# A change to a kernel

A Trainium2 kernel in raw Bass. Each change is traced through the code before it is run; then its result is given, and at the end why.

## The inputs

From the reference program:

~~~python
D_MODEL = 1024
BATCH = 1
SEQ = 256
DEPTH = 2
N_META = 16
N_A_LAYERS = DEPTH // 2
N_B_LAYERS = DEPTH - N_A_LAYERS
N_HEADS = 8
HEAD_DIM = D_MODEL // N_HEADS
N_KV_HEADS = 2
GROUP = N_HEADS // N_KV_HEADS
ROPE_THETA = 500000.0
IDX_HEADS = 4
IDX_DIM = 64
INDEX_TOPK = 256
Q_BLOCK = 128
PEER_HEADS = 8
PEER_QUERY_DIM = 256
PEER_HALF = PEER_QUERY_DIM // 2
N_KEYS = 128
N_EXPERTS = N_KEYS * N_KEYS
PEER_TOPK = 16
PEER_CHUNK = 128
RMS_EPS = 1e-6
A_Q = N_HEADS * HEAD_DIM
A_K = N_KV_HEADS * HEAD_DIM
A_V = N_KV_HEADS * HEAD_DIM
A_QI = IDX_HEADS * IDX_DIM
A_KI = IDX_DIM
A_WI = IDX_HEADS
A_COLS = A_Q + A_K + A_V + A_QI + A_KI + A_WI
A_SPLITS = [A_Q, A_Q + A_K, A_Q + A_K + A_V, A_Q + A_K + A_V + A_QI, A_Q + A_K + A_V + A_QI + A_KI]
kernel_name = "yoco_dsa_stickbreak_peer_meta"
_drawn_inputs = setup_inputs
def setup_inputs(seed: int = 0) -> dict:
    key = jax.random.key(seed)
    ks = jax.random.split(key, 20)
    f32 = jnp.float32
    hd = N_HEADS * HEAD_DIM
    def nrm(k, shape, scale):
        return jax.random.normal(k, shape, f32) * scale
    def gain(k, shape):
        return 1.0 + 0.02 * jax.random.normal(k, shape, f32)
    return {
        "x": nrm(ks[0], (BATCH, SEQ, D_MODEL), 1.0),
        "meta_tokens": nrm(ks[1], (N_META, D_MODEL), 1.0),
        "a_norm": gain(ks[2], (N_A_LAYERS, D_MODEL)),
        "a_w_in": nrm(ks[3], (N_A_LAYERS, D_MODEL, A_COLS), D_MODEL ** -0.5),
        "a_q_norm": gain(ks[4], (N_A_LAYERS, HEAD_DIM)),
        "a_k_norm": gain(ks[5], (N_A_LAYERS, HEAD_DIM)),
        "a_w_o": nrm(ks[6], (N_A_LAYERS, hd, D_MODEL), hd ** -0.5),
        "kv_norm": gain(ks[7], (D_MODEL,)),
        "kv_w": nrm(ks[8], (D_MODEL, 2 * N_KV_HEADS * HEAD_DIM), D_MODEL ** -0.5),
        "b_norm": gain(ks[9], (N_B_LAYERS, D_MODEL)),
        "b_w_q": nrm(ks[10], (N_B_LAYERS, D_MODEL, hd), D_MODEL ** -0.5),
        "b_w_o": nrm(ks[11], (N_B_LAYERS, hd, D_MODEL), hd ** -0.5),
        "ffn_norm": gain(ks[12], (DEPTH, D_MODEL)),
        "peer_w_q": nrm(ks[13], (DEPTH, D_MODEL, PEER_HEADS * PEER_QUERY_DIM), D_MODEL ** -0.5),
        "peer_subkeys": nrm(ks[14], (DEPTH, 2, N_KEYS, PEER_HALF), PEER_HALF ** -0.5),
        "peer_u": nrm(ks[15], (DEPTH, N_EXPERTS, D_MODEL), D_MODEL ** -0.5),
        "peer_v": nrm(ks[16], (DEPTH, N_EXPERTS, D_MODEL), 0.1),
    }
def setup_inputs(seed=0):
    import zlib
    import numpy as np
    out = dict(_drawn_inputs(seed))
    spreads = {}
    factors = {'a_q_norm': 8.0, 'a_k_norm': 8.0, 'kv_norm': 4.544, 'b_norm': 8.0, 'ffn_norm': 5.525}
    for name, (base, spread) in spreads.items():
        noise = np.random.default_rng([zlib.crc32(name.encode()), seed]).standard_normal(out[name].shape)
        drawn = base * np.exp(spread * noise) if base else spread * noise
        out[name] = __import__('jax').numpy.asarray(drawn.astype(out[name].dtype))
    for name, factor in factors.items():
        out[name] = (out[name] * factor).astype(out[name].dtype)
    return out
~~~

## The kernel

This version passes the check below. Parts that the changes do not touch are left out, as marked.

~~~python
from contextlib import ExitStack
import concourse.bass as bass
from concourse import mybir
F32 = mybir.dt.float32
U32 = mybir.dt.uint32
ALU = mybir.AluOpType
ACT = mybir.ActivationFunctionType
AX = mybir.AxisListType
P = 128
D = 1024
KC = D // P
META = 16
TILES = 3
NT = [META, P, P]
OFF = [0, META, META + P]
T = META + 2 * P
KEYS = [META, META + P, T]
# ... lines 18 to 21 left out
TOPK = 64
# ... lines 23 to 26 left out
SEL = 16
# ... lines 28 to 31 left out
NEG = -1.0e30
# ... lines 33 to 39 left out
XC = META + P
class Chain:
    def __init__(self, eng, sem):
        self.eng, self.sem, self.n = eng, sem, 0
# ... lines 44 to 48 left out
    def do(self, ins):
        self.mark(ins)
        self.need()
def build(nc, x, meta, a_norm, a_w_in, a_q_norm, a_k_norm, a_w_o, kv_norm, kv_w, b_norm, b_w_q, b_w_o,
          ffn_norm, peer_w_q, peer_subkeys, peer_u, peer_v, rope, out):
    u_rows = peer_u.rearrange("l e d -> (l e) d")
    v_rows = peer_v.rearrange("l e d -> (l e) d")
    with ExitStack() as ctx:
        def sb(name, cols, dt=F32, rows=P):
            return ctx.enter_context(nc.sbuf_tensor(name, [rows, cols], dt))
        def sem(name):
            return ctx.enter_context(nc.semaphore(name))
# ... lines 61 to 69 left out
        hx = hx_t[:, :].rearrange("p (i d) -> p i d", d=D)
        x1_t = sb("x_norm_T", KC * XC)
        xT = x1_t[:, :].rearrange("p (c n) -> p c n", n=XC)
# ... lines 73 to 82 left out
        dg_t = sb("diagonals", 16 * P)
# ... lines 84 to 92 left out
        q_t = [sb("q_T0", HEADS * META), sb("q_T1", HEADS * P), sb("q_T2", HEADS * P)]
# ... lines 94 to 97 left out
        o_t = [sb("heads_T0", HEADS * META), sb("heads_T", HEADS * P)]
        oT = [a[:, :].rearrange("p (h n) -> p h n", h=HEADS) for a in o_t]
        oT = [oT[0], oT[1], oT[1]]
        PJ = {1: s_t[:, 0:1920], 0: xr_t[:, 0:1920], 2: re_t[:, 256:2176]}
        PJ = {(i, part): a for i, a in PJ.items() for part in ("x", "k", "qa", "qb")}
        PJ[0, "q"], PJ[2, "q"], PJ[2, "k"] = xr_t[:, 0:Q_COLS], xr_t[:, 2 * D:2 * D + Q_COLS], s_t[:, D:D + 1280]
        PJ = {k: a.rearrange("p (b d) -> p b d", d=P) for k, a in PJ.items()}
# ... lines 105 to 117 left out
        BIAS0 = sb("bias_T0", META)
# ... lines 119 to 123 left out
        g_rows = xr_t[:, 2560:2688]
        gcol = sb("gain_columns", 40)
        sk_rows = xr_t[:, 2048:2560].rearrange("p (m d) -> p m d", d=P)
        skT_t = sb("subkeys_T", 4 * P)
        skT = skT_t[:, :].rearrange("p (m k) -> p m k", k=P)
        ident = sb("ident", P)
        ones = sb("ones", 1)
        iota16 = sb("iota16", SEL)
        XS = sb("select_tokens", P)
        XSEL = sb("tokens_of_rows", META)
# ... lines 134 to 140 left out
        pick = sb("pick", SEL, U32)
# ... lines 142 to 147 left out
        GE = sb("gate_exp", SEL)
# ... lines 149 to 161 left out
        m8 = sb("max8", 8)
        s_x = [sem(f"s_x{i}") for i in range(TILES)]
        s_small = sem("s_small")
        s_rope = sem("s_rope")
        s_win = [sem(f"s_win{c}") for c in range(8)]
        s_wb = [sem(f"s_wb{k}") for k in range(WB)]
        s_wbu = sem("s_wbu")
        s_wqu = sem("s_wqu")
        s_h0 = sem("s_h0")
        s_h0s = sem("s_h0s")
        s_h0S = sem("s_h0S")
# ... lines 173 to 178 stand in the diff
        s_ssq = sem("s_ssq")
        s_ms = sem("s_ms")
        s_root = sem("s_root")
        s_rstd = sem("s_rstd")
        s_xh = sem("s_xh")
        s_xhT = sem("s_xhT")
        s_xT = sem("s_xT")
        s_proj = sem("s_proj")
        s_pj = sem("s_pj")
        s_pjd = sem("s_pjd")
        s_hms = sem("s_hms")
# ... lines 190 to 232 left out
        PARTS = {p: n + 1 for n, p in enumerate(((1, "x"), (0, "x"), (0, "k"), (1, "k"), (1, "qa"), (1, "qb"),
                                                 (2, "x"), (2, "k"), (2, "q"), (0, "q")))}
        EVICTED = {p: n + 1 for n, p in enumerate(((1, "x"), (0, "x"), (1, "qa"), (1, "qb"), (2, "x"), (2, "q"), (0, "q")))}
        COPIED = {0: 1, 1: 2, 2: 3}
        NORMED = {p: n + 1 for n, p in enumerate(((0, "k"), (1, "k"), (1, "qa"), (1, "qb"), (2, "k"), (2, "q"), (0, "q")))}
        INDEXED = {1: 1, 0: 2, 2: 3}
        TURNED = {p: n + 1 for n, p in enumerate(("x", "k", (1, "qa"), (1, "qb"), (2, "x"), (2, "k"), (2, "q"), (0, "q")))}
        WITH_Q = {(1, "qa"): 1, (1, "qb"): 2, (2, "q"): 3, (0, "q"): 4}
# ... lines 241 to 245 left out
                 [("a_wo", m) for m in range(8)] + [("pq0", m) for m in range(16)] + \
                 ([("kv", m) for m in range(4)] + [("b_wq", m) for m in range(8)] +
                  [("b_wo", m) for m in range(8)] + [("pq1", m) for m in range(16)]) * 2
        EVENTS = {}
        for _l, _i in ((0, 1), (0, 2), (1, 1), (1, 2)):
            for _k, _m in ((("pq", 4),) if _l == 0 else (("kv", 2), ("bq", 2), ("pq", 4))):
                for _q in range(_m):
                    EVENTS[_l, _i, _k, _q] = len(EVENTS)
        SCORES = {}
        for _l, _i, _n in ((0, 1, 4), (0, 2, 4), (0, 0, 1), (1, 1, 4), (1, 2, 4)):
            for _q in range(_n):
# ... lines 257 to 263 stand in the diff
        def pv_bank(l, i, g):
            return 4 if (l, i) == (0, 1) else 3
        def logit_banks(l, i, g):
            n, keys = NT[i], KEYS[i]
            if (l, i) == (0, 1):
                return bank[:n, 2 - 2 * g:4 - 2 * g, :].rearrange("p b (t k) -> p (b t) k", k=256)[:, :, :keys]
            return bank[:n, 0:4, :keys]
        def weights_at(l, i, g):
            return XH[:, :].rearrange("p (j m) -> p j m", m=512) if (l, i, g) == (0, 1, 1) else PT
        def logits_at(l, i, g):
            return R4 if (l, i, g) == (0, 1, 1) else L
        PTD = {(0, 1): 0, (0, 2): 2, (1, 1): 4, (1, 2): 6}
        FIN = {(0, 1): 1, (0, 0): 2, (0, 2): 3, (1, 1): 4, (1, 2): 5}
        HEAD_RANGE = {"q": (0, 8), "qa": (0, 4), "qb": (4, 8), "k": (8, 10)}
        def first_block(l, i, kind):
            at = {"wo": 0, "pq": 8} if l == 0 else {"kv": 0, "bq": 4, "wo": 12, "pq": 20}
# ... lines 280 to 285 left out
        for _m in range(1, NG):
            for _p in range(ROUTE_STEPS):
                _at = (15 if _m == 2 else max(16 * (_m - 1) - 3, 0)) + _p
                ROUTE_AT.setdefault(divmod(_at, 16), []).append((_m, _p))
        ENDS = {7: (0, 1), 8: (0, 0), 16: (0, 2), 24: (1, 1), 32: (1, 2)}
        def half_work(l, i, g, slots):
            return [(k, name, l, i, g) for k, name in zip(slots, ("logits", "soft_a", "soft_b", "turn", "turned", "pv"))] + \
                ([(slots[2] + 1, "soft_c", l, i, g), (slots[2] + 2, "soft_d", l, i, g)] if l else [])
        def norm_work(k, kind, i):
            return [(k, "norm", kind, i), (k + 1, "xhT", kind, i), (k + 2, "xT", kind, i)]
        def blocks_work(name, what, blocks, slots):
# ... lines 297 to 303 stand in the diff
                     (17, "qk_a", 0, "q"), (17, "qk", 0, "q"), (19, "qk_b", 0, "q"), (20, "qkT", 0, "q"), (20, "qk_out", 0, "q")] +
                    blocks_work("pq", (0, 1), range(8, 12), (15, 17, 19, 21)) + [(23, "scores", 0, 1, 2)] +
                    half_work(0, 0, 0, (24, 24, 24, 25, 25, 26)) + half_work(0, 0, 1, (27, 27, 27, 28, 28, 29)) +
                    blocks_work("pq", (0, 1), range(12, 16), (24, 26, 28, 29)) + [(30, "scores", 0, 1, 3)] +
                    half_work(0, 2, 0, (31, 31, 33, 35, 37, 38)) + half_work(0, 2, 1, (40, 40, 42, 44, 46, 47)) +
                    blocks_work(*wo, range(0, 4), (48, 51, 53, 56)) + [(58, "res", 0, 2, 0)] +
                    blocks_work(*wo, range(4, 8), (59, 61, 64, 67)) + [(69, "res", 0, 2, 1)] +
                    norm_work(70, "f0", 0) + [(71, "xrow0"), (72, "xrow", 0, 0)] +
                    norm_work(72, "f0", 2) + [(74, "xrow", 0, 2)] +
                    blocks_work(*pq, range(16), (75, 77, 79, 81, 83, 84, 86, 88, 90, 92, 94, 96, 98, 100, 102, 104)) +
                    [(84, "scores", 0, 2, 0), (91, "scores", 0, 2, 1), (98, "scores", 0, 2, 2), (106, "scores", 0, 2, 3),
                     (106, "scores", 0, 0, 0)])
        def attention_b(i):
            wo, pq = ("wo", (1, i)), ("pq", (1, i))
            return ((norm_work(18, "b", 0) if i == 1 else []) + norm_work(20 if i == 1 else 19, "b", i) +
# ... lines 319 to 324 left out
                    blocks_work(*pq, range(16), (92, 94, 95, 97, 98, 100, 101, 103, 104, 106, 107, 109, 110, 112, 113, 115)) +
                    [(99, "scores", 1, i, 0), (105, "scores", 1, i, 1), (111, "scores", 1, i, 2), (117, "scores", 1, i, 3)])
        work = {}
        for first, steps in ((0, attention_a()), (9, attention_b(1)), (17, attention_b(2))):
            for slot, *what in steps:
                work.setdefault(GROUPS[first + slot // 16], []).append((slot % 16, *what))
        def gaps(steps, n, slot):
            for k, name, *what in work.get(GROUPS[n], ()):
                if k == slot and name in steps:
                    steps[name](*what)
        block = ctx.enter_context(nc.Block())
# ... lines 336 to 352 stand in the diff
                    sp.dma_start(qg[:, :], a_q_norm.broadcast_to([P, P])).then_inc(s_rope, 16)
                    sp.dma_start(kg[:, :], a_k_norm.broadcast_to([P, P])).then_inc(s_rope, 16)
                if part == "k":
                    sp.dma_start(hx[:, 2, :], x[0, P:2 * P, :]).then_inc(s_x[2], 16)
            sp.dma_start(grow[:, :], ffn_norm[0:1].broadcast_to([P, D])).then_inc(s_grow, 16)
            rows = {"a_wo": a_w_o[0], "b_wo": b_w_o[0], "pq0": peer_w_q[0], "pq1": peer_w_q[1], "kv": kv_w,
                    "b_wq": b_w_q[0]}
            rows = {k: w.rearrange("(c p) n -> p c n", p=P) for k, w in rows.items()}
            for b, (kind, m) in enumerate(STREAM):
                if b >= WB:
                    sp.wait_ge(s_wbu, b - WB + 1)
                if b == STEPS[1, 1]:
                    sp.wait_ge(s_xr, 3)
                    sp.dma_start(grow[:, :], ffn_norm[1:2].broadcast_to([P, D])).then_inc(s_grow, 16)
                at, cols = 2 * (m % 4), 512 * (m // 4)
                if STEPS[0, 1] + 8 <= b < STEPS[0, 1] + 12:
                    at, cols = 4 * (m % 2), 256 * (m // 2)
                    sp.dma_start(wb1[:, b % WB, :, :], rows[kind][:, at:at + 4, cols:cols + 256]).then_inc(s_wb[b % WB], 16)
                else:
                    sp.dma_start(wb[:, b % WB, :, :], rows[kind][:, at:at + 2, cols:cols + 512]).then_inc(s_wb[b % WB], 16)
            for i in (1, 2):
                sp.wait_ge(s_fin, FIN[1, i])
                sp.dma_start(out[0, (i - 1) * P:i * P, :], hx[:, i, :]).then_inc(s_out, 16)
            sp.wait_ge(s_out, 32)
# ... lines 377 to 392 stand in the diff
                               base=P + META, pattern=[[-1, T + 1]], channel_multiplier=1)
            pool.affine_select(out=BIAS0[:META, :], in_=BIAS0[:META, :], compare_op=ALU.is_ge,
                               fill=NEG, base=0, pattern=[[-1, META]], channel_multiplier=1).then_inc(s_const, 1)
            for h in range(HEADS):
                c.do(pool.affine_select(out=XSEL[:, :], in_=XSEL[:, :], compare_op=ALU.not_equal, fill=1.0,
                                        base=-META * h, pattern=[[-1, META]], channel_multiplier=1))
            pool.sem_inc(s_const, 1)
            def gather(table, ids, k, slot):
                pool.indirect_dma_start(
                    out=ring[:, slot, :], out_offset=None, in_=table,
                    in_offset=bass.IndirectOffsetOnAxis(ap=ids[:, k:k + 1], axis=0)).then_inc(s_ld[slot], 16)
# ... lines 404 to 426 left out
        def _(act):
            c = Chain(act, s_actc)
            A = act.activation
            def norm(kind, i):
# ... lines 431 to 435 left out
                if kind == "a":
                    act.wait_ge(s_x[i], 16)
                elif kind == "b":
                    act.wait_ge(s_fin, FIN[0, i])
                else:
                    act.wait_ge(s_res, WO_CHUNK[0 if kind == "f0" else 1, i or 2] + 2)
                A(XH[:n, :], hx[:n, i, :], ACT.Square, accum_out=SSQ[:n, k:k + 1]).then_inc(s_ssq, 1)
                act.wait_ge(s_ms, k + 1)
                A(RT[:n, k:k + 1], MS[:n, k:k + 1], ACT.Sqrt).then_inc(s_root, 1)
                act.wait_ge(s_rstd, k + 1)
                A(XH[:n, :], hx[:n, i, :], ACT.Copy, scale=RS[:n, k:k + 1]).then_inc(s_xh, 1)
            def project(i, part):
                n, b, pj = NT[i], PBANK[i, part], PJ[i, part]
                act.wait_ge(s_proj, PARTS[i, part])
                if part == "q":
                    src, own = bank[:n, b:b + 2, :].rearrange("p b (h d) -> p (b h) d", d=P), hs if i else hs0
                    A(pj[:n, 0:8, :], src, ACT.Copy)
                    for h in range(8):
                        ins = A(JUNKQ[:n, h, :], src[:, h, :], ACT.Square, accum_out=own[:n, h:h + 1])
                elif part == "k":
                    A(pj[:n, 8:10, :], bank[:n, b, 0:256].rearrange("p (h d) -> p h d", d=P), ACT.Copy)
                    A(V[:n, i, :], bank[:n, b, 256:512], ACT.Copy).then_inc(s_pjd, 1)
                    return
                elif part != "x":
                    h0 = HEAD_RANGE[part][0]
                    A(pj[:n, h0:h0 + 4, :], bank[:n, b, :].rearrange("p (h d) -> p h d", d=P), ACT.Copy)
                    for h in range(4):
                        ins = A(JUNK[:n, h0 + h, :], bank[:n, b, P * h:P * h + P], ACT.Square, accum_out=hs[:n, h0 + h:h0 + h + 1])
                elif i == 0:
                    ins = A(pj[:n, 14, 0:64], bank[:n, b, 0:64], ACT.Copy)
                else:
                    A(pj[:n, 12:15, :].rearrange("p b d -> p (b d)")[:, 0:320], bank[:n, b, 0:320], ACT.Copy)
                    ins = A(WI[:n, i, :], bank[:n, b, 320:324], ACT.Copy)
                ins.then_inc(s_pj, 1)
            def qk(i, part):
# ... lines 471 to 473 left out
                A(own[:n, 20 + h0:20 + h1], own[:n, h0:h1], ACT.Sqrt).then_inc(s_hroot, 1)
            def qk_out(i, part):
                n, (h0, h1) = NT[i], HEAD_RANGE[part]
                act.wait_ge(s_qkT, TURNED[i, part])
                if part in ("qa", "qb"):
                    src = bank[:, 4 if part == "qa" else 5, :].rearrange("p (h n) -> p h n", n=n)
# ... lines 480 to 483 left out
            def select(i):
# ... lines 485 to 492 left out
            def soft(l, i, g):
# ... lines 494 to 499 left out
                else:
                    c.do(A(E4[:n, :, :keys], E4[:n, :, :keys], ACT.Exp, scale=-1.0))
                    A(E4[:n, :, :keys], E4[:n, :, :keys], ACT.Ln, bias=1.0).then_inc(s_e2, 1)
            def soft_d(l, i, g):
# ... lines 504 to 506 left out
            def turned(l, i, g):
# ... lines 508 to 510 left out
                if (l, i, g) == (0, 1, 0):
                    A(weights_at(l, i, g)[:META, 0, :GROUP * n], bank[:META, turn_bank(l, i, g, 0), :GROUP * n], ACT.Copy).then_inc(s_PTd, 1)
# ... lines 513 to 517 left out
            def pq(l, i, m):
                if m % 4 < 3:
                    return
                q, e, se = m // 4, EVENTS[l, i, "pq", m // 4], SCORES[l, i, m // 4]
                w = XC if (l, i) == (0, 2) else P
                b = 2 + 2 * (e % 2)
                act.wait_ge(s_wbu, first_block(l, i, "pq") + m + 1)
                if se:
                    act.wait_ge(s_s, se - 1)
                if (l, i, q) == (0, 1, 0):
                    A(QT[:, 0, 2:4, 0:P], bank[:, b + 1, 0:2 * P].rearrange("p (m n) -> p m n", n=P), ACT.Copy).then_inc(s_ev, 1)
                    return
                src = bank[:, b:b + 2, 0:2 * w].rearrange("p b (m n) -> p b m n", n=w)
                if w == XC:
                    A(QM[:, :, :].rearrange("p c (h t) -> p h c t", t=META)[:, 2 * q:2 * q + 2], src[:, :, :, 0:META], ACT.Copy)
                A(QT[:, q % 2, :, 0:w].rearrange("p (b m) n -> p b m n", b=2), src, ACT.Copy).then_inc(s_ev, 1)
# ... lines 534 to 549 left out
            def first_head():
                act.wait_ge(s_wbu, first_block(0, 1, "pq") + 2)
# ... lines 552 to 555 left out
            def kv(i, m):
                if m < 3:
                    return
                e = EVENTS[1, i, "kv", 0]
                act.wait_ge(s_wbu, first_block(1, i, "kv") + 4)
                a, w = (0, META + P) if i == 1 else (META + P, P)
                A(kT[:, :, a:a + w], bank[:, 2:4, :w], ACT.Copy).then_inc(s_ev, 1)
                if i == 1:
                    A(V[:META, 0, :], bank[:META, 5, 0:256], ACT.Copy)
                A(V[:, i, :], bank[:, 4, 0:256], ACT.Copy).then_inc(s_ev, 1)
            def bq(i, m):
                if m % 4 < 3:
                    return
                e = EVENTS[1, i, "bq", m // 4]
                act.wait_ge(s_wbu, first_block(1, i, "bq") + m + 1)
# ... lines 571 to 577 stand in the diff
            project(0, "x")
            norm("a", 2)
            qk(0, "k")
            select(1)
            qk(1, "k")
            project(1, "qa")
            qk(1, "qa")
            project(1, "qb")
            qk_out(1, "qa")
            qk(1, "qb")
            A(GE[:, 0:1], ones[:, 0:1], ACT.Exp)
            project(2, "x")
            qk_out(1, "qb")
# ... lines 591 to 596 left out
            select(2)
            norm("f0", 1)
            def gate_exp(m):
                act.wait_ge(s_best, m + 1)
                A(GE[:, :], best[:, :], ACT.Exp, bias=nb0[:, :], accum_out=GS[:, 0:1]).then_inc(s_gexp, 1)
# ... lines 602 to 606 left out
                A(GL[:, a], DOT[n % 2][:, a], ACT.Gelu).then_inc(s_gelu, 1)
            def diagonals(n, half):
                act.wait_ge(s_act, 2 * n + half + 1)
                w, own = (P, ident) if GROUPS[n][1] else (META, XSEL)
                for k in range(8 * half, 8 * half + 8):
                    if n and k % 4 == 0:
                        act.wait_ge(s_vused, 16 * (n - 1) + k + 4)
                    A(DG[:, k, :w], own[:, :], ACT.Copy, scale=AV[n % 2][:, k:k + 1]).then_inc(s_DG, 1)
            first_head()
            pq(0, 1, 3)
            project(2, "k")
# ... lines 618 to 623 stand in the diff
                if n == NG:
                    diagonals(n - 1, 1)
                    break
                for k in range(16):
                    if k == 8:
                        gelu(n, 0)
                    if k == 11:
                        diagonals(n, 0)
                    if n and k == 3:
                        diagonals(n - 1, 1)
                    gaps(gap, n, k)
# ... lines 635 to 638 left out
        def _(dve):
# ... lines 640 to 645 left out
            def inverse_root(dst, ms, root, tmp):
                c.do(dve.reciprocal(dst, root))
                c.do(tt(tmp, ms, dst, ALU.mult))
                c.do(tt(tmp, tmp, dst, ALU.mult))
                c.do(ts(tmp, tmp, -0.5, 1.5, ALU.mult, ALU.add))
                return tt(dst, dst, tmp, ALU.mult)
            def norm(kind, i):
# ... lines 653 to 657 left out
            def xt(kind, i):
                k, n = NORM[kind, i], NT[i]
                o = META if i else 0
                if kind == "a":
                    outs = [("a", xT if i == 1 else xT2)]
                elif kind == "b":
                    outs = [("kv", xT2)] + ([("b", xT)] if i else [])
                else:
                    outs = [(kind, xT)]
# ... lines 667 to 682 left out
            def rotate(view, i, hd, at, heads, tmp=TMP):
# ... lines 684 to 692 left out
                c.do(tt(t[3], a, sin, ALU.mult))
# ... lines 694 to 700 left out
            def index(i):
                n, pj, a = NT[i], PJ[i, "x"], 0 if i else 4
                dve.wait_ge(s_pj, EVICTED[i, "x"])
                heads = pj[:n, 12:15, :].rearrange("p b (t d) -> p (b t) d", d=64)
                c.do(rotate(heads[:, a:5, :], i, 8, 32, 5 - a, TMPX))
                dve.tensor_copy(pj[:n, 14, 64:128], pj[:n, 14, 0:64]).then_inc(s_ix, 1)
            def qk(i, part, half=0):
                n, p, pj = NT[i], NORMED[i, part], PJ[i, part]
# ... lines 709 to 712 left out
                else:
                    dve.wait_ge(s_pj, EVICTED[i, part])
                qk = pj[:n, h0:h1, :]
# ... lines 716 to 724 left out
                if part == "k":
                    sq = TMP[:n, :heads * P].rearrange("p (h d) -> p h d", d=P)
                    c.do(tt(sq, qk, qk, ALU.mult))
                    c.do(dve.reduce_sum(ms, sq, AX.X))
# ... lines 729 to 731 left out
                c.do(inverse_root(rs, ms, rt, tmp))
                c.do(tt(qk, qk, rs.unsqueeze(2).broadcast_to([n, heads, P]), ALU.mult))
                gain = kg if part == "k" else qg
                c.do(tt(qk, qk, gain[:n, :].unsqueeze(1).broadcast_to([n, heads, P]), ALU.mult))
                rotate(qk, i, 16, 0, heads).then_inc(s_roped, 1)
            def qk_a(i, part):
                qk(i, part, 1)
            def qk_b(i, part):
                qk(i, part, 2)
            def index_out(i):
# ... lines 742 to 744 left out
                if i == 1:
                    dve.tensor_copy(kiT[:, 0:META], bank[:, b, 384:400])
                dve.tensor_copy(kiT[:, OFF[i]:OFF[i] + P], bank[:, b, 256:384]).then_inc(s_qkd, 1)
            def k_out(i):
                dve.wait_ge(s_qkT, TURNED["k" if i == 1 else (2, "k")])
                b = 3 if i == 1 else 0
                if i == 1:
                    dve.tensor_copy(kT[:, :, 0:META], bank[:, b, 256:288].rearrange("p (h n) -> p h n", n=META))
                dve.tensor_copy(kT[:, :, OFF[i]:OFF[i] + P], bank[:, b, 0:256].rearrange("p (h n) -> p h n", n=P)).then_inc(s_qkd, 1)
            def later(i, strict):
                a = P + META - OFF[i] + strict
                return LATER[:NT[i], a:a + KEYS[i]]
            def select(i, rounds=range(TOPK // 8)):
                n, keys = NT[i], KEYS[i]
                if rounds[0] == 0:
                    dve.wait_ge(s_relu, i)
                    c.do(ts(SC[:n, :keys], R4[:n, 0, :keys], WI[:n, i, 0:1], None, ALU.mult))
                    for h in range(1, IDX_HEADS):
                        c.do(stt(SC[:n, :keys], R4[:n, h, :keys], WI[:n, i, h:h + 1], SC[:n, :keys], ALU.mult, ALU.add))
                    c.do(tt(SC[:n, :keys], SC[:n, :keys], later(i, 0), ALU.min))
                for r in rounds:
                    src, dst = (SC, WK) if r % 2 == 0 else (WK, SC)
                    c.do(dve.max(m8[:n, :], src[:n, :keys]))
                    c.do(dve.match_replace(dst[:n, :keys], m8[:n, :], src[:n, :keys], TAKEN))
                if rounds[-1] == TOPK // 8 - 1:
                    c.do(ts(BIAS[:n, :keys], SC[:n, :keys], TAKEN_BELOW, NEG, ALU.is_gt, ALU.mult))
                    c.do(tt(BIAS[:n, :keys], BIAS[:n, :keys], later(i, 0), ALU.min))
# ... lines 772 to 779 left out
            def soft_a(l, i, g):
# ... lines 781 to 784 left out
                if l == 0:
# ... lines 786 to 789 left out
                    c.do(dve.reduce_max(red[:n, r:r + 4], z, AX.X))
# ... lines 791 to 795 left out
            def soft_b(l, i, g):
# ... lines 797 to 800 left out
                if l == 0:
                    c.do(dve.reduce_sum(red[:n, r + 4:r + 8], z, AX.X))
                    c.do(dve.reciprocal(red[:n, r + 8:r + 12], red[:n, r + 4:r + 8]))
# ... lines 804 to 806 left out
                c.do(stt(e, z, 0.0, e, ALU.max, ALU.add))
                mask = later(i, 1).unsqueeze(1).broadcast_to([n, GROUP, keys])
                c.mark(stt(e, mask, 0.0, e, ALU.is_gt, ALU.mult))
            def soft_c(l, i, g):
                n, keys = NT[i], KEYS[i]
                c.need()
                for h in range(GROUP):
                    ins = dve.tensor_tensor_scan(C4[:n, h, 0:keys][:, ::-1], ones[:n, :].broadcast_to([n, keys]),
                                                 E4[:n, h, 0:keys][:, ::-1], 0.0, ALU.mult, ALU.add)
                c.mark(ins)
            def soft_d(l, i, g):
                n, keys = NT[i], KEYS[i]
                z, cs = logits_at(l, i, g)[:n, :, :keys], C4[:n, :, :keys]
                mask = later(i, 1).unsqueeze(1).broadcast_to([n, GROUP, keys])
                c.need()
                c.do(tt(z, z, cs, ALU.subtract))
                tt(z, z, mask, ALU.min).then_inc(s_e3, 1)
            def res(l, i, m):
                q = WO_CHUNK[l, i] + m
                dve.wait_ge(s_wo, q + 1)
                d = slice(512 * m, 512 * m + 512)
# ... lines 828 to 834 stand in the diff
                norm("a", i)
                xt("a", i)
            dve.wait_ge(s_rope, 64)
            index(1)
            index(0)
            norm("a", 2)
# ... lines 841 to 846 stand in the diff
            xt("a", 2)
            qk(1, "qa")
            k_out(1)
            qk(1, "qb")
            for g in range(2):
                soft_a(0, 1, g)
                soft_b(0, 1, g)
            index(2)
            turned(0, 1, 1)
            index_out(2)
            select(2, range(0, 4))
            res(0, 1, 0)
            res(0, 1, 1)
            xt("f0", 1)
            norm("f0", 1)
            xrow(0, 1)
            def route(m, p):
# ... lines 864 to 892 left out
                elif p == 4:
                    c.do(dve.max(best[:, 0:8], cand[:, :]))
                    dve.max_index(pick[:, 0:8], best[:, 0:8], cand[:, :])
                    c.mark(dve.match_replace(cand2[:, :], best[:, 0:8], cand[:, :], TAKEN))
                elif p == 5:
                    c.do(dve.max(best[:, 8:16], cand2[:, :]))
                    dve.max_index(pick[:, 8:16], best[:, 8:16], cand2[:, :])
                    ts(nb0[:, :], best[:, 0:1], -1.0, None, ALU.mult).then_inc(s_best, 1)
                elif p == 6:
                    dve.wait_ge(s_best, m + 1)
                    ts(pick_a[:, 0:16], pick[:, :], 4, None, ALU.logical_shift_right)
                    ts(pick_a[:, 16:32], pick[:, :], 15, None, ALU.bitwise_and)
                    c.do(dve.tensor_copy(top_f[:, :], top_i[:, :]))
                    c.mark(dve.tensor_copy(pick_f[:, :], pick_a[:, :]))
                elif p == 7:
                    oh = OH[:, :].rearrange("p (k a) -> p k a", a=16)
                    c.do(tt(oh, pick_f[:, :].unsqueeze(2).broadcast_to([P, 32, 16]),
# ... lines 910 to 914 left out
                else:
                    c.do(dve.reduce_sum(id_f[:, 0:32], OH[:, :].rearrange("p (k a) -> p k a", a=16), AX.X))
                    c.do(stt(id_f[:, 32:48], id_f[:, 0:16], float(NKEYS), id_f[:, 16:32], ALU.mult, ALU.add))
# ... lines 918 to 921 left out
                    c.do(dve.reciprocal(GS[:, 1:2], GS[:, 0:1]))
                    c.do(ts(GA[m % 4][:, :], GE[:, :], GS[:, 1:2], None, ALU.mult))
            def weigh(n, half):
                a = slice(8 * half, 8 * half + 8)
                dve.wait_ge(s_gelu, 2 * n + half + 1)
                if n >= 2:
                    dve.wait_ge(s_DG, 16 * (n - 2) + 8 * half + 8)
                tt(AV[n % 2][:, a], GL[:, a], GA[n % 4][:, a], ALU.mult).then_inc(s_act, 1)
            def fin(n):
                l, i = ENDS[n]
                dve.wait_ge(s_vused, 16 * n + 16 - (len(TAIL) if n == NG - 1 else 0))
                tt(hx[:NT[i], i, :], hx[:NT[i], i, :], bank[:NT[i], 6:8, :].rearrange("p b n -> p (b n)"), ALU.add).then_inc(s_fin, 1)
# ... lines 934 to 940 stand in the diff
                    slot = k % RING
                    dve.wait_ge(s_ld[slot], 16 * (2 * n + k // RING + 1))
                    if 16 * n + k:
                        dve.wait_ge(s_dots, 16 * n + k)
                    stt(ring[:, slot, :], ring[:, slot, :], 1.0, x_row, ALU.mult, ALU.mult,
                        accum_out=DOT[n % 2][:, k:k + 1]).then_inc(s_dots, 1)
                    if n and k == 2:
                        weigh(n - 1, 1)
                    if k == 10:
                        weigh(n, 0)
                    if k == 14 and n - 1 in ENDS:
                        fin(n - 1)
                    gaps(gap, n, k)
                    for m, p in ROUTE_AT.get((n, k), ()):
                        route(m, p)
            weigh(NG - 1, 1)
            dve.wait_ge(s_act, 2 * NG)
            for k in TAIL:
                slot = RING + k % RING
                dve.wait_ge(s_ld[slot], 16 * (2 * NG - 2 + k // RING + 1))
                c.do(stt(hx[:, 2, :], ring[:, slot, :], AV[(NG - 1) % 2][:, k:k + 1], hx[:, 2, :], ALU.mult, ALU.add))
            fin(NG - 1)
        @block.tensor
        def _(pe):
# ... lines 965 to 971 stand in the diff
                ins = put(bank[:, 1, P * m:P * m + P], sk_rows[:, m, :])
            ins.then_inc(s_tr, 1)
            def xht(kind, i):
                k, n = NORM[kind, i], NT[i]
                src = XH[:n, :]
                if (kind, i) == ("f0", 1):
                    src = hx[:n, i, :]
                else:
                    pe.wait_ge(s_xh, k + 1)
                for hf in range(2):
                    if (kind, i) == ("f0", 1):
# ... lines 983 to 989 left out
            def project(i, part, chunks=range(KC)):
                n, b = NT[i], PBANK[i, part]
                src, o = (xT, META) if i == 1 else (xT2, META if i else 0)
                if chunks[0] == 0:
                    pe.wait_ge(s_xT, XTC[NORM["a", i]])
                    if (i, part) == (1, "k"):
                        pe.wait_ge(s_qkd, KEPT["x"])
                    elif part in ("qa", "qb"):
                        pe.wait_ge(s_relu, 1)
                    elif (i, part) == (2, "x"):
                        pe.wait_ge(s_pj, EVICTED[0, "x"])
                    elif (i, part) == (2, "k"):
                        pe.wait_ge(s_pj, EVICTED[2, "x"])
                    elif (i, part) == (2, "q"):
# ... lines 1004 to 1010 stand in the diff
                    cols = [(0, 512), (512, 1024)] if part == "q" else [(1792, 1856)] if (i, part) == (0, "x") else [PCOLS[part]]
                    for m, (a, z) in enumerate(cols):
                        w = w_q[:, cc, a:z] if a < Q_COLS else w_r[:, cc, a - Q_COLS:z - Q_COLS]
                        ins = mm(bank[:n, b + m, :z - a], src[:, cc, o:o + n], w, start=cc == 0, stop=cc == KC - 1)
                    if (i, part) == (0, "q") and cc < KC - 1:
                        ins.then_inc(s_wqu, 1)
                if chunks[-1] == KC - 1:
                    ins.then_inc(s_proj, 1)
            def index_t(i):
                pe.wait_ge(s_ix, INDEXED[0 if i == 1 else 2])
                b = 2 if i == 1 else 6
# ... lines 1022 to 1025 left out
                if i == 1:
                    ins = put(bank[:, b, 384:400], PJ[0, "x"][:META, 14, :])
                ins.then_inc(s_qkT, 1)
            def k_t(i):
                pe.wait_ge(s_roped, NORMED[i, "k"])
                b = 3 if i == 1 else 0
                pe.wait_ge(s_pj, EVICTED[i, "x"])
                if i == 2:
                    pe.wait_ge(s_S, 1)
                for m in range(2):
                    ins = put(bank[:, b, P * m:P * m + P], PJ[i, "k"][:, 8 + m, :])
                    if i == 1:
                        a = 256 + META * m
                        ins = put(bank[:, b, a:a + META], PJ[0, "k"][:META, 8 + m, :])
                ins.then_inc(s_qkT, 1)
            def qk_t(i, part):
                n, pj, (h0, h1) = NT[i], PJ[i, part], HEAD_RANGE[part]
# ... lines 1043 to 1050 left out
                b = {"q": 0, "qa": 4, "qb": 5}[part]
                for h in range(h0, h1):
                    a = (h - h0) * n
                    ins = put(bank[:, b + a // 512, a % 512:a % 512 + n], pj[:n, h, :])
                ins.then_inc(s_qkT, 1)
            def select(i):
# ... lines 1057 to 1063 left out
            def logits(l, i, g):
                n, keys = NT[i], KEYS[i]
                if (l, i) == (0, 1):
                    pe.wait_ge(s_qk, WITH_Q[1, "qb" if g else "qa"])
# ... lines 1068 to 1070 left out
                    else:
                        pe.wait_ge(s_pj, EVICTED[1, "qb"])
                elif l == 0 and g == 0:
                    pe.wait_ge(s_S, 4 if i else 3)
                if l == 1 and g == 0:
                    pe.wait_ge(s_ev, EVENTS[1, i, "bq", 1] + 1)
# ... lines 1077 to 1106 left out
            def two_banks(e):
                if e >= 2:
                    pe.wait_ge(s_ev, e - 1)
                return 2 + 2 * (e % 2)
            def wo(l, i, m):
# ... lines 1112 to 1120 left out
                for k in range(2):
                    h = 2 * (m % 4) + k
                    ins = mm(bank[:, 3 + 2 * hf, :], oT[i][:, h, :], w[:, k, :], start=h == 0, stop=h == HEADS - 1)
                    if (l, i) == (0, 2):
                        ins = mm(bank[:META, 4, :], oT[0][:, h, :], w[:, k, :], start=h == 0, stop=h == HEADS - 1)
                ins.then_inc(s_wbu, 1)
                if m % 4 == 3:
                    pe.wait_ge(s_wbu, b + 1)
                    pe.sem_inc(s_wo, 1)
            def pq(l, i, m):
                o, w = (0, META + P) if (l, i) == (0, 2) else (META, P)
                b, e = first_block(l, i, "pq") + m, EVENTS[l, i, "pq", m // 4]
# ... lines 1133 to 1138 stand in the diff
                    for k in range(4):
                        cc = 4 * (m % 2) + k
                        for q in range(2):
                            ins = mm(bank[:, to + m // 2, P * q:P * q + P], wb1[:, b % WB, k, P * q:P * q + P], xT[:, cc, o:o + w],
                                     start=cc == 0 and q == 0, stop=cc == KC - 1, skip_group_check=True)
                    ins.then_inc(s_wbu, 1)
                    return
                for k in range(2):
                    cc = 2 * (m % 4) + k
                    for q in range(4):
                        a = w * (q % 2)
                        ins = mm(bank[:, to + q // 2, a:a + w], ws[:, k, P * q:P * q + P], xT[:, cc, o:o + w],
                                 start=cc == 0 and q % 2 == 0, stop=cc == KC - 1, skip_group_check=True)
                ins.then_inc(s_wbu, 1)
            def scores(l, i, q):
# ... lines 1154 to 1158 left out
                pe.wait_ge(s_ev, EVENTS[l, i or 2, "pq", q if i else 3] + 1)
                for k in range(2 if se == 0 else 0, 4 if i else 2):
                    qs = QM[:, k, :] if i == 0 else QT[:, q % 2, k, :][:, META:XC] if (l, i) == (0, 2) else QT[:, q % 2, k, 0:P]
# ... lines 1162 to 1168 left out
            def xrow0():
                pe.wait_ge(s_xh, NORM["f0", 0] + 1)
                for m in range(2):
                    ins = mm(bank[:, m, :], XS[:META, :], XH[:META, 512 * m:512 * m + 512], start=True, stop=True)
                ins.then_inc(s_xr0, 1)
            def kv(i, m):
                b, e = first_block(1, i, "kv") + m, EVENTS[1, i, "kv", 0]
# ... lines 1176 to 1179 left out
                o, w = (0, META + P) if i == 1 else (META, P)
                ws = weights(b)
                for k in range(2):
# ... lines 1183 to 1186 left out
                    ins = mm(bank[:, 4, 0:256], xT2[:, cc, META:META + P], ws[:, k, 256:512], start=first, stop=last)
                    if i == 1:
                        ins = mm(bank[:META, 5, 0:256], xT2[:, cc, 0:META], ws[:, k, 256:512], start=first, stop=last)
                ins.then_inc(s_wbu, 1)
            def bq(i, m):
                b, e = first_block(1, i, "bq") + m, EVENTS[1, i, "bq", m // 4]
                to = two_banks(e) if m % 4 == 0 else 2 + 2 * (e % 2)
                ws = weights(b)
                for k in range(2):
                    cc = 2 * (m % 4) + k
                    for h in range(4):
                        ins = mm(bank[:, to, P * h:P * h + P], ws[:, k, P * h:P * h + P], xT[:, cc, META:META + P],
                                 start=cc == 0 and h == 0, stop=cc == KC - 1, skip_group_check=True)
                ins.then_inc(s_wbu, 1)
            gap = {"xhT": xht, "qkT": qk_t, "logits": logits, "turn": turn, "pv": pv, "wo": wo,
                   "pq": pq, "scores": scores, "xrow0": xrow0, "kv": kv, "bq": bq}
# ... lines 1203 to 1210 left out
            select(1)
            project(1, "k")
            project(1, "qa")
            xht("a", 2)
            project(1, "qb", range(0, 4))
            k_t(1)
            project(1, "qb", range(4, 8))
            qk_t(1, "qa")
# ... lines 1219 to 1221 left out
            qk_t(1, "qb")
# ... lines 1223 to 1235 left out
            select(2)
# ... lines 1237 to 1240 left out
            for m in range(3):
                pq(0, 1, m)
            first_scores()
            pq(0, 1, 3)
            project(2, "k", range(6, 8))
            scores(0, 1, 0)
            project(2, "q")
            k_t(2)
            project(0, "q")
            def v_sum(n, k):
                l, i, j = GROUPS[n]
                w, slot = (P if i else META), RING + k % RING
# ... lines 1253 to 1259 stand in the diff
                pe.wait_ge(s_ld[slot], 16 * (2 * n + k // RING + 1))
                first = k == 0 and (n == 0 or n - 1 in ENDS)
                for m in range(2):
# ... lines 1263 to 1268 stand in the diff
                if s < 16 * NG:
                    gaps(gap, s // 16, s % 16)
_INS = ["x", "meta_tokens", "a_norm", "a_w_in", "a_q_norm", "a_k_norm", "a_w_o", "kv_norm", "kv_w", "b_norm",
        "b_w_q", "b_w_o", "ffn_norm", "peer_w_q", "peer_subkeys", "peer_u", "peer_v"]
def _rope_table():
    import numpy as np
    pos = np.arange(T, dtype=np.float32)
    cols = []
    for r in (32, 16):
        inv = np.float32(500000.0) ** (-np.arange(r // 2, dtype=np.float32) * np.float32(2.0) / np.float32(r))
# ... lines 1279 to 1296 left out
~~~

## The check

Each version is built for the chip and then run in the instruction-level simulator with its race detector on. The run must end, and the outputs must be finite and agree with the reference within bounds. A version can fail by a data race, a semaphore race, a deadlock, NaN or inf, wrong values, a read of memory that it has not written, or a refusal by the build. The simulator fills memory that was never written with NaN and refuses most reads of bytes that still belong to an earlier tile.

## Change 1, to the kernel above

~~~diff
--- before.py
+++ after.py
@@ -173,6 +173,8 @@
         s_ev = sem("s_ev")
         s_grow = sem("s_grow")
         s_const = sem("s_const")
+        s_ones = sem("s_ones")
+        s_ident = sem("s_ident")
         s_constp = sem("s_constp")
         s_tr = sem("s_tr")
         s_setup = sem("s_setup")
@@ -257,7 +259,7 @@
                 SCORES[_l, _i, _q] = len(SCORES)
         WO_CHUNK = {(0, 1): 0, (0, 2): 2, (1, 1): 4, (1, 2): 6}
         PBANK = {(1, "x"): 3, (0, "x"): 7, (0, "k"): 6, (1, "k"): 2, (1, "qa"): 0, (1, "qb"): 1, (2, "x"): 7, (2, "k"): 7,
-                 (2, "q"): 6, (0, "q"): 6}
+                 (2, "q"): 6, (0, "q"): 2}
         PCOLS = {"x": (1536, A_COLS), "k": (1024, 1536), "qa": (0, 512), "qb": (512, 1024)}
         def turn_bank(l, i, g, j):
             return 2 - 2 * g + j if (l, i) == (0, 1) else (0, 4, 5)[j]
@@ -297,7 +299,7 @@
             return [(k, name, *what, m) for m, k in zip(blocks, slots, strict=True)]
         def attention_a():
             wo, pq = ("wo", (0, 2)), ("pq", (0, 2))
-            return ([(2, "pj", 2, "q"), (9, "pj", 0, "q")] +
+            return ([(2, "pj", 2, "q"), (4, "k_out", 2), (9, "pj", 0, "q")] +
                     [(k, "pick", 2, range(r, r + 1)) for k, r in zip((9, 10, 11, 12), range(4, 8))] +
                     blocks_work("pq", (0, 1), range(4, 8), (10, 11, 12, 13)) + [(14, "scores", 0, 1, 1)] +
                     [(15, "qk_a", 2, "q"), (15, "qk", 2, "q"), (17, "qk_b", 2, "q"), (18, "qkT", 2, "q"), (18, "qk_out", 2, "q"),
@@ -336,17 +338,21 @@
         @block.sync
         def _(sp):
             sp.dma_start(hx[:, 1, :], x[0, 0:P, :]).then_inc(s_x[1], 16)
-            sp.dma_start(hx[:META, 0, :], meta).then_inc(s_x[0], 16)
-            for n, g in enumerate((a_norm[0], kv_norm, b_norm[0], ffn_norm[0], ffn_norm[1])):
-                sp.dma_start(g_rows[8 * n:8 * n + 8, :], g.rearrange("(c p) -> c p", p=P)).then_inc(s_small, 16)
-            sp.dma_start(sk_rows, peer_subkeys.rearrange("l c k d -> k (l c) d")).then_inc(s_small, 16)
             w_rows = a_w_in[0].rearrange("(c p) n -> p c n", p=P)
-            for k, part in enumerate(("x", "k", "qa", "qb")):
+            def w_in(k, part):
                 a, z = PCOLS[part]
                 for hf in range(2):
                     c = slice(4 * hf, 4 * hf + 4)
                     w = w_q[:, c, a:z] if a < Q_COLS else w_r[:, c, a - Q_COLS:z - Q_COLS]
                     sp.dma_start(w, w_rows[:, c, a:z]).then_inc(s_win[2 * k + hf], 16)
+            w_in(0, "x")
+            for n, g in enumerate((a_norm[0], kv_norm, b_norm[0], ffn_norm[0], ffn_norm[1])):
+                sp.dma_start(g_rows[8 * n:8 * n + 8, :], g.rearrange("(c p) -> c p", p=P)).then_inc(s_small, 16)
+            sp.dma_start(sk_rows, peer_subkeys.rearrange("l c k d -> k (l c) d")).then_inc(s_small, 16)
+            sp.dma_start(hx[:META, 0, :], meta).then_inc(s_x[0], 16)
+            for k, part in enumerate(("x", "k", "qa", "qb")):
+                if k:
+                    w_in(k, part)
                 if part == "x":
                     sp.dma_start(RO[:META, 0, :], rope[0:META, :]).then_inc(s_rope, 16)
                     sp.dma_start(RO[:, 1:3, :], rope[META:T, :].rearrange("(i p) c -> p i c", p=P)).then_inc(s_rope, 16)
@@ -377,16 +383,17 @@
         @block.gpsimd
         def _(pool):
             c = Chain(pool, s_constp)
-            pool.memset(ident[:, :], 0.0)
+            pool.memset(ones[:, :], 1.0).then_inc(s_ones, 1)
+            c.do(pool.memset(ident[:, :], 0.0))
+            pool.affine_select(out=ident[:, :], in_=ident[:, :], compare_op=ALU.not_equal, fill=1.0, base=0,
+                               pattern=[[-1, P]], channel_multiplier=1).then_inc(s_ident, 1)
             pool.memset(XSEL[:, :], 0.0)
-            pool.memset(ones[:, :], 1.0)
             pool.memset(l_t[:, :], 0.0)
             pool.memset(BIAS0[:, :], 0.0)
             pool.memset(LATER[:, :], -MASKED)
             c.do(pool.iota(iota16[:, :], pattern=[[1, SEL]], base=0, channel_multiplier=0,
                            allow_small_or_imprecise_dtypes=True))
-            c.do(pool.affine_select(out=ident[:, :], in_=ident[:, :], compare_op=ALU.not_equal, fill=1.0, base=0,
-                                    pattern=[[-1, P]], channel_multiplier=1))
+            pool.wait_ge(s_ident, 1)
             pool.tensor_copy(XS[:GT, :].rearrange("p (h t) -> p h t", t=GT),
                              ident[:GT, :GT].unsqueeze(1).broadcast_to([GT, HEADS, GT]))
             pool.affine_select(out=LATER[:, :], in_=LATER[:, :], compare_op=ALU.is_ge, fill=MASKED,
@@ -571,7 +578,8 @@
                 A(qT[i][:, m - 3:m + 1, :], bank[:, 2 + 2 * (e % 2), :].rearrange("p (h n) -> p h n", n=P), ACT.Copy).then_inc(s_ev, 1)
             gap = {"norm": norm, "qk": qk, "qk_out": qk_out, "soft_a": soft, "soft_d": soft_d, "turned": turned,
                    "pv": pv, "pq": pq, "scores": scores, "kv": kv, "bq": bq, "pj": project}
-            act.wait_ge(s_const, 2)
+            act.wait_ge(s_ones, 1)
+            A(GE[:, 0:1], ones[:, 0:1], ACT.Sqrt)
             norm("a", 1)
             norm("a", 0)
             project(1, "x")
@@ -618,6 +626,7 @@
             scores(0, 1, 0)
             gate_exp(0)
             qk(2, "k")
+            act.wait_ge(s_const, 2)
             for n in range(NG + 1):
                 if n:
                     gelu(n - 1, 1)
@@ -828,7 +837,7 @@
                 if (l, i) == (0, 2):
                     tt(hx[:META, 0, d], hx[:META, 0, d], bank[:META, 4, :], ALU.add)
                 tt(hx[:, i, d], hx[:, i, d], bank[:, 3 + 2 * m, :], ALU.add).then_inc(s_res, 1)
-            gap = {"norm": norm, "xT": xt, "qk_a": qk_a, "qk_b": qk_b, "pick": select, "soft_a": soft_a, "soft_b": soft_b, "soft_c": soft_c, "soft_d": soft_d,
+            gap = {"norm": norm, "xT": xt, "qk_a": qk_a, "qk_b": qk_b, "pick": select, "k_out": k_out, "soft_a": soft_a, "soft_b": soft_b, "soft_c": soft_c, "soft_d": soft_d,
                    "turned": turned, "res": res,
                    "xrow": xrow}
             for i in (1, 0):
@@ -841,6 +850,7 @@
             index_out(1)
             project(0)
             qk(0, "k")
+            dve.wait_ge(s_const, 2)
             select(1)
             project(1)
             qk(1, "k")
@@ -934,7 +944,6 @@
             for p in range(ROUTE_STEPS):
                 route(0, p)
             qk(2, "k")
-            k_out(2)
             for n in range(NG):
                 x_row = XR[:, GROUPS[n][1], :]
                 for k in range(16):
@@ -965,7 +974,7 @@
             mm = pe.matmul
             def put(dst, src):
                 return pe.transpose(dst, src, ident[:src.shape[0], :src.shape[0]])
-            pe.wait_ge(s_const, 2)
+            pe.wait_ge(s_ident, 1)
             pe.wait_ge(s_small, 96)
             put(bank[:, 0, 0:40], g_rows[:40, :])
             for m in range(4):
@@ -1004,7 +1013,7 @@
                         pe.wait_ge(s_relu, 2)
                         pe.wait_ge(s_pjd, COPIED[2])
                     elif (i, part) == (0, "q"):
-                        pe.wait_ge(s_pj, EVICTED[2, "q"])
+                        pe.wait_ge(s_ev, EVENTS[0, 1, "pq", 0] + 1)
                 for cc in chunks:
                     if cc % 4 == 0 and (i, part) in ((1, "x"), (0, "k"), (1, "qa"), (1, "qb")):
                         pe.wait_ge(s_win[2 * ("x", "k", "qa", "qb").index(part) + cc // 4], 16)
@@ -1133,6 +1142,8 @@
                 if m == 0:
                     pe.wait_ge(s_xT, XTC[NORM[("f0", "f1")[l], i]])
                     pe.wait_ge(s_relu, 2)
+                if (l, i, m) == (0, 1, 8):
+                    pe.wait_ge(s_pj, EVICTED[0, "q"])
                 to = two_banks(e) if m % 4 == 0 else 2 + 2 * (e % 2)
                 ws = weights(b)
                 if (l, i) == (0, 1) and m < 4:
@@ -1253,7 +1264,7 @@
                 if n == NG - 1 and k in TAIL:
                     return
                 if k == 0 and n == 0:
-                    pe.wait_ge(s_pj, EVICTED[0, "q"])
+                    pe.wait_ge(s_pj, EVICTED[2, "q"])
                 elif k == 0 and n - 1 in ENDS:
                     pe.wait_ge(s_fin, FIN[l, i] - 1)
                 pe.wait_ge(s_DG, 16 * n + k + 1)
@@ -1263,6 +1274,7 @@
                     ins = mm(bank[:w, 6 + m, :], DG[:, k, :w], ring[:, slot, 512 * m:512 * m + 512],
                              start=first, stop=k == (14 if n == NG - 1 else 15) and n in ENDS)
                 ins.then_inc(s_vused, 1)
+            pe.wait_ge(s_const, 2)
             for s in range(16 * NG + LAG):
                 if s >= LAG:
                     v_sum((s - LAG) // 16, (s - LAG) % 16)
~~~

### Trace

1. The hunks in order.
 - (a) New semaphores s_ones and s_ident.
 - (b) PBANK[(0,"q")] moves from bank 6 to bank 2; part "q" takes two banks, so 6,7 become 2,3.
 - (c) attention_a gains (4,"k_out",2).
 - (d) The SP queue reorders its loads: w_in "x" first, meta after the small loads.
 - (e) Pool: ones first with s_ones, ident with s_ident, then the rest.
 - (f) ACT: the wait s_const>=2 becomes s_ones>=1, plus a dummy Sqrt into GE; s_const>=2 comes later, before the main loop.
 - (g) DVE: k_out in gap, s_const>=2 before select(1), k_out(2) leaves the prologue.
 - (h) PE: s_ident>=1 first; project(0,"q") waits s_ev; pq(0,1,8) waits EVICTED[0,"q"]; v_sum waits EVICTED[2,"q"]; s_const>=2 before the loop.

2. SP order. Does any wait count a shared semaphore partially? s_small still receives five gain loads plus subkeys, 6*16 = 96, and PE waits 96. s_x[0] and s_x[1] are separate. s_win[0..7] each get one load. In the loop k=0 skips w_in and still issues the rope loads, whose total is unchanged. `w_rows` is defined before `w_in` uses it. SP has no waits here, so the order closes.

3. Pool. `pool.memset(ones).then_inc(s_ones, 1)`; then `c.do(pool.memset(ident, 0.0))` marks s_constp and waits, so the affine_select reads a finished memset. It increments s_ident. XSEL, l_t, BIAS0 and LATER memsets follow; c.do(iota) waits on s_constp for iota's own count. Are the LATER/BIAS0/XSEL memsets finished before their affine_selects? The old code had two c.do calls after these memsets (iota and ident); now there is one, plus the s_ident wait. Each select has the same pattern of access per core as its memset: core k serves its own 16 partitions and starts N+1 after its share of N, as the Trainium skill page on the GPSIMD engine states. In either version the iota comes after all these memsets and is waited on, so the same completion covers them. XS copies ident[:GT,:GT] after the s_ident wait; it reads and writes the same partitions. That closes.

4. Who reads ones, ident, l_t, BIAS0, LATER, XSEL, iota16 and XS before s_const>=2? ACT's first use is `A(GE[:, 0:1], ones[:, 0:1], ACT.Sqrt)` after s_ones: written. ACT also uses `bias=1.0` and DVE `ones` in soft_c, much later. PE uses ident in put, after s_ident; GT-row XS in xrow0 and XSEL are loop work after s_const. BIAS0 and LATER are read by DVE select(1), after the DVE wait. ACT prologue, among others: norm, project, qk, select(1) relu into R4, gate_exp, first_head, scores. `own` = ident or XSEL in diagonals occurs in the loop, after s_const. ACT select reads bank logits and is not shown to read constants.

5. l_t is zeroed by Pool. L is a view of l_t, presumably used for logits and turning. Who writes it first? DVE soft_a(0,1,0) comes after select(1), hence after s_const. R4 is at a left-out line and may alias something; ACT's select(1) writes R4 upon s_idx. Could R4 or PE-side PJ regions overlap l_t? PJ lies in s_t, xr_t and re_t. The printed logits_at returns R4 or L as different names. If an early ACT write (R4) lay in l_t, the memset would race; that name's definition is left out. PE transposes into PSUM only. The DVE prologue touches TMP, TMPX and xT before its wait. Question open only in unseen lines.

6. GE dummy write: the Sqrt writes GE[:,0:1]; later Exp writes it, same ACT engine. Is same-engine WAW checked? The old code had an Exp write of GE followed by gate_exp(0) in the same way, with in-order ACT between. It closes with the strict FIFO of ScalarE, a fact the Trainium skill gives on the PSUM page.

7. DVE s_const: does DVE read constants before its wait? norm, xt, index, qk, index_out, project: xt reads gcol and PSUM, copied from put after s_ident. qk(0,"k") uses kg, from s_rope>=64. iota16 is used in route, after. Closed as printed.

8. k_out(2). Its wait is `s_qkT >= TURNED[(2,"k")]` = 6, bank 0. PE k_t(2) follows project(2,"q") in the prologue. project(2,"q") uses banks 6,7. Bank 0 is next used by whom? In work: qkT (2,"q") at slot 18 writes banks 0,1; its guard is in left-out 1043-1050. k_out(2) increments s_qkd on DVE at slot 4, still before "pick" 9, and qk(2,"q") at 15-17 on DVE comes after k_out in DVE order, and qk_t(2,"q") waits s_roped from DVE qk(2,"q"). So bank 0's read precedes, in issue order, a roped increment many chained DVE instructions later. s_qkd order: KEPT presumably counts x, k for 1, then (2,"x") by index_out(2), then (2,"k"); order unchanged.
 scores(0,1,1) at slot 14 and scores(0,1,0) write what banks? Left out (1154-1168); likely 0,1 or 4,5. scores(0,1,0) precedes k_t(2) on PE. scores(0,1,1) at slot 14 on PE comes after k_out at slot 4 only by DVE; PE's slot pacing follows v_sum lag and s_DG/s_ld. If scores use bank 0, a guard is needed; formerly k_out(2) preceded DVE group 0 and route(1) lay later too. PE at slot 14 with LAG: scores(0,1,1) waits `s_ev >= EVENTS[0,1,"pq",1]+1`, not DVE. The scores bank is not printed; in the old version k_out preceded no PE wait before slot 14 either, except v_sum through s_DG -> act -> s_dots at k=10, weigh. k_out at slot 4 precedes weigh(0,0) at k=10, so any v_sum(0,·) reached orders it the same as before.

9. Bank 2,3 for (0,"q"). The first pq, (0,1) q=0, is e=0: `two_banks(0)` = 2, banks 2,3; ACT evicts m=0..3 with `first_head()` (the left-out part, bank 2 likely) and pq(0,1,3), which increments s_ev. EVENTS[0,1,"pq",0] = 0, so project(0,"q") waits s_ev>=1, meaning QT copy of bank 3 done; first_head precedes it in ACT order and PE first_scores needs its result. Next: pq block 4 (e=1): banks 4,5 at slots 10-13. Block 8: e=2, banks 2,3, `two_banks(2)` waits s_ev>=1, and the new wait EVICTED[0,"q"]=7 at m==8. ACT project(0,"q") is evicted at slot (9,"pj",0,"q"). Blocks 8 at slot 15 or later. In PE, project(0,"q") now writes banks 2,3 in the prologue; EVICTED order (2,"q") 6 then (0,"q") 7 by ACT at slots 2 and 9. Do soft banks or k_t touch 2,3 between? k_t(2) is bank 0; (0,1) logits and turn use 0-3 with pv 4, all before project(0,"q"). scores might use 0,1. qk_out/qkT (2,"q") bank 0,1. Logits (0,0) and (0,2) at 24+ use bank 0:4 with waits s_S; bank 2,3 are then in the pq chain, block 8-11 evicted by 21, block 12 is e=3, banks 4,5. pv (0,0) bank 3 at 26.

10. Deadlock test. PE project(0,"q") waits s_ev>=1, ACT pq(0,1,3) waits s_wbu for block 3, issued on PE before. But s_wqu increments from project(0,"q") free weights for SP or others, unchanged position. PE v_sum(0,0) waits s_pj>=6, ACT slot 2. ACT reaches slot 2 with s_pj 6 from s_proj (2,"q")=9, issued earlier. Bank 6,7 as v_sum destination: previous users include (2,"x"), (2,"k") on bank 7 and index_t(2) bank 6, (2,"q") 6,7. Eviction 6 covers the copies; (0,"x") bank 7 precedes. ACT slot 9 waits s_proj 10, PE prologue. PE block 8 at slot 15 waits ACT slot 9: ACT before it needs gelu(0,0) at k=8, on DVE k=7 dots; no PE dependence beyond slot 10 pq. No cycle shows.

11. Same-bank timing of the pq-chain ACT event: s_ev for e=1 at ACT slot 13 follows slot 9. ACT JUNKQ/hs0 for (0,"q") unchanged at slot 9. PE reads: project(0,"q") reads w_q, xT2 unchanged. The PE closing wait s_const>=2 is satisfied by Pool alone.

12. The printed lines close every new access. The riskiest are the move of (0,"q") to banks 2,3, closed by the s_ev wait before and the EVICTED[0,"q"] wait at m==8, and the early start before Pool's l_t memset, resting on unseen aliases. The forecast is a pass with that residue.

Verdict before the run: it passes the check (chance of passing: 71 in 100).

### Result

The version failed with a data race.

~~~text
RaceCondition: Single-core race (core 0)
WRITE(diagonals) without proper synchronization with prior op WRITE(diagonals) which is Activation instruction #55, but this WRITE is only synchronized with Activation instructions through #53.
Prior Instruction I-4722 : ACT Activation out=[dt.float32@diagonals_set+1024:[[2048, 128], [1, 128]], dt.float32@head_sums_set:[[40, 128], [1, 1]]] in=[dt.float32@banks_set+3072:[[4096, 128], [1, 128]], 0, 1, 0] func=ActivationFunctionType.Square 
Current Instruction I-4736 : ACT Activation out=[dt.float32@diagonals_set+1024:[[2048, 16], [1, 128]], dt.float32@head_sums0_set:[[40, 16], [1, 1]]] in=[dt.float32@banks_set+1024:[[4096, 16], [1, 128]], 0, 1, 0] func=ActivationFunctionType.Square 
~~~

## Trying a fix

The message names two ACT Squares. I-4722, instruction #55, reads `banks_set+3072`, bank 6: head 0 of `project(2, "q")`. I-4736 reads `banks_set+1024`, bank 2: head 0 of `project(0, "q")`, 16 rows. Both write `JUNKQ[:n, 0, :]` at `diagonals_set+1024`; the later is ordered only through #53. Before, PE waited for `EVICTED[2, "q"]` ahead of `project(0, "q")`, so ACT's `s_proj` wait for 10 also covered #55. The change replaced that PE wait by one on `s_ev`, and the path was lost; trace step 11 only called JUNKQ unchanged. A repair can order the second projection's scratch writes after the first's. ACT itself can wait for `s_pj` at 6; restoring the PE wait would also order them, but would undo the early start in banks 2 and 3.

~~~diff
--- before.py
+++ after.py
@@ -455,4 +455,6 @@
                 n, b, pj = NT[i], PBANK[i, part], PJ[i, part]
                 act.wait_ge(s_proj, PARTS[i, part])
+                if (i, part) == (0, "q"):
+                    act.wait_ge(s_pj, EVICTED[2, "q"])
                 if part == "q":
                     src, own = bank[:n, b:b + 2, :].rearrange("p b (h d) -> p (b h) d", d=P), hs if i else hs0
~~~

The last Square of `project(2, "q")` raises `s_pj` to 6, so waiting for 6 orders all eight earlier JUNKQ writes before the new ones. It was issued at slot 2, ahead of slot 9 on ACT, so no deadlock arises, and no count changes. The remaining risk is a second fault once hidden: the scores banks against `k_out(2)`, or another order that the old PE wait carried through left-out lines. Chance of passing: 77 in 100.

The patched version passed the check.

The pass confirms that ACT's wait for `s_pj` at 6 supplies the missing completion order; the patched version was not run on a chip. The patch cures the fault and keeps PE's earlier start. It also holds back the `A(pj[:n, 0:8, :], src, ACT.Copy)` of tile 0, which does not write `JUNKQ`; the wait could stand just before the Squares. The forecast's risk about the scores banks guessed at left-out lines; no such fault was reported.

## Why change 1 failed

The rule that decides the case comes from the message: two overlapping ACT writes need completion order even on that one engine. A wait protects more than the buffer it was written for. PE's old wait stood before the matmuls of `project(0, "q")` for the sake of banks 6 and 7, and through `s_proj` it carried back to ACT the completion of ACT's own scratch writes. `s_ev` >= 1 carries nothing of `project(2, "q")`.

On a chip this pair should harm nothing: no printed line reads `JUNKQ`, and the sums go to different buffers, `hs` and `hs0`. That is not run.

The trace in hindsight. Step 11 went wrong: "ACT JUNKQ/hs0 for (0,"q") unchanged at slot 9". The code there was unchanged, but its ordering was not. Step 9 tested the replaced PE wait only for banks 2 and 3, and step 10 only for deadlock and for banks 6 and 7. No step asked what else `s_pj` >= `EVICTED[2, "q"]` had ordered. Step 12's "The printed lines close every new access" was therefore false.

Step 6 also closed a same-engine double write of `GE` by "strict FIFO". Queue order alone is not the completion order that the checker asks for. No run reported the `GE` pair, and the patched version keeps those lines.

Step 8 guessed at the banks of `scores` ("likely 0,1 or 4,5"), though it had no printed support for them. Step 4 likewise says that `select(1)` reads `BIAS0`; the printed lines of `select` read `LATER` through `later` and write `BIAS`, and show no read of `BIAS0`.

To carry over. When a wait is removed or replaced, on whatever engine it stands, list every ordering that the old wait carried transitively, including back to the engine that made the increment and its shared scratch outputs such as `JUNKQ`. Then find for each one that is still needed another wait or an explicit drain that carries it.
